# A change to a kernel

A Trainium2 kernel in raw Bass. Each change is traced through the code before it is run; then its result is given, and at the end why.

## The inputs

From the reference program:

~~~python
D_MODEL = 2048
BATCH = 1
SEQ = 256
DEPTH = 1
HEAD_DIM = 128
HA = 8
HA_KV = 2
H_IDX = 16
D_IDX = 64
TOPK_MAX = 256
HB = 8
ROPE_THETA = 500000.0
ROT_A = HEAD_DIM // 4
ROT_IDX = D_IDX // 4
Q_BLOCK = 128
D_FF = -(-8 * D_MODEL // (3 * 256)) * 256
D_PLE = 256
EPS = 1e-6
NEG_INF = float('-inf')
SPLIT_SIZES = (
    HA * HEAD_DIM,
    HA_KV * HEAD_DIM,
    HA_KV * HEAD_DIM,
    H_IDX * D_IDX,
    D_IDX,
    H_IDX,
    HB * HEAD_DIM,
    HB * HEAD_DIM,
    HB * HEAD_DIM,
    HB,
    D_MODEL,
    D_MODEL,
)
N_IN = sum(SPLIT_SIZES)
kernel_name = 'hybrid_dsa_fox_gated_block'
_drawn_inputs = setup_inputs
def setup_inputs(seed: int = 0) -> dict:
    key = jax.random.key(seed)
    ks = jax.random.split(key, 17)
    f32 = jnp.float32
    def normal(k, shape, fan_in):
        return jax.random.normal(k, shape, f32) * fan_in ** -0.5
    def gain(k, shape):
        return 1.0 + 0.05 * jax.random.normal(k, shape, f32)
    wa = HA * HEAD_DIM
    wb = HB * HEAD_DIM
    return {
        'x': jax.random.normal(ks[0], (BATCH, SEQ, D_MODEL), f32),
        'p': jax.random.normal(ks[1], (DEPTH, BATCH, SEQ, D_PLE), f32),
        'positions': jnp.broadcast_to(jnp.arange(SEQ, dtype=jnp.int32), (BATCH, SEQ)),
        'g_mix': gain(ks[2], (DEPTH, D_MODEL)),
        'w_in': normal(ks[3], (DEPTH, D_MODEL, N_IN), D_MODEL),
        'b_f': 1.0 + 0.5 * jax.random.normal(ks[4], (DEPTH, HB), f32),
        'w_o_a': normal(ks[5], (DEPTH, wa, D_MODEL), wa),
        'w_o_b': normal(ks[6], (DEPTH, wb, D_MODEL), wb),
        'w_out': normal(ks[7], (DEPTH, D_MODEL, D_MODEL), D_MODEL),
        'g_ffn': gain(ks[8], (DEPTH, D_MODEL)),
        'w_ffn_gate': normal(ks[9], (DEPTH, D_MODEL, D_FF), D_MODEL),
        'w_ffn_up': normal(ks[10], (DEPTH, D_MODEL, D_FF), D_MODEL),
        'w_ffn_down': normal(ks[11], (DEPTH, D_FF, D_MODEL), D_FF),
        'g_ple': gain(ks[12], (DEPTH, D_MODEL)),
        'w_ple_gate': normal(ks[13], (DEPTH, D_MODEL, D_MODEL), D_MODEL),
        'w_ple_proj': normal(ks[14], (DEPTH, D_PLE, D_MODEL), D_PLE),
        'g_final': gain(ks[15], (D_MODEL,)),
    }
def setup_inputs(seed=0):
    import zlib
    import numpy as np
    out = dict(_drawn_inputs(seed))
    spreads = {}
    factors = {'g_ple': 7.262}
    for name, (base, spread) in spreads.items():
        noise = np.random.default_rng([zlib.crc32(name.encode()), seed]).standard_normal(out[name].shape)
        drawn = base * np.exp(spread * noise) if base else spread * noise
        out[name] = jnp.asarray(drawn.astype(out[name].dtype))
    for name, factor in factors.items():
        out[name] = (out[name] * factor).astype(out[name].dtype)
    return out
~~~

## The kernel

This version passes the check below. Parts that the changes do not touch are left out, as marked.

~~~python
import concourse.bass as bass
from concourse import mybir
F32 = mybir.dt.float32
F32R = mybir.dt.float32r
I32 = mybir.dt.int32
ALU = mybir.AluOpType
ACT = mybir.ActivationFunctionType
AX_X = mybir.AxisListType.X
ds = bass.ds
P = 128
D_MODEL, TOK, D_FF, D_PLE = 2048, 256, 5632, 256
HA, HA_KV, H_IDX, D_IDX, HB, HEAD = 8, 2, 16, 64, 8, 128
# ... lines 13 to 15 left out
KT = D_MODEL // P
KT_O = HA * HEAD // P
KT_FF = D_FF // P
KT_PLE = D_PLE // P
GROUP = 256
SLOTS = 4
KC = 4
CHUNK = KC * GROUP
SCALE = HEAD ** -0.5
# ... lines 25 to 31 stand in the diff
AT_KA = AT_QA + HA * HEAD
AT_VA = AT_KA + HA_KV * HEAD
AT_QI = AT_VA + HA_KV * HEAD
AT_KI = AT_QI + H_IDX * D_IDX
# ... lines 36 to 38 left out
AT_VB = AT_KB + HB * HEAD
AT_FB = AT_VB + HB * HEAD
AT_GA = AT_FB + HB
AT_GB = AT_GA + D_MODEL
U_SMALL = 0
U_QI = U_SMALL + 1
U_QB = U_QI + 4
# ... lines 46 to 54 left out
U_FFN = U_OUT + 8
N_FFN = D_FF // GROUP
U_DOWN = U_FFN + 2 * N_FFN
U_PROJ = U_DOWN + 3 * 8
U_PLE = U_PROJ + 1
# ... lines 60 to 70 stand in the diff
        self.eng, self.sem, self.fixed, self.moving = eng, sem, 0, 0
    def step(self, ins):
# ... lines 73 to 83 stand in the diff
    p_rows = p[0, 0].rearrange("(b q) n -> q b n", q=P)
# ... lines 85 to 91 left out
    def sb(name, kb, shape, dt=F32):
        return nc.alloc_sbuf_tensor_at(name, [P, *shape], dt, offset=base + int(kb * 1024))
    res = sb("res", 0, [KT, TOK])
    heads_o = sb("heads_o", 16, [KT, 2 * TOK], F32R)
    xg = sb("xg", 16, [KT, 2 * TOK], F32R)
    hn = sb("hn", 48, [KT, 2 * TOK], F32R)
# ... lines 98 to 100 left out
    q_idx = sb("q_idx", 80, [KT_O, TOK])
    rope = sb("rope", 104, [4, 2 * TOK])
# ... lines 103 to 106 left out
    kib = sb("kib", 99, [2 * TOK])
    junk = sb("junk", 64, [2, D_MODEL])
    x_tok = sb("x_tok", 112, [2, D_MODEL])
# ... lines 110 to 115 stand in the diff
    ws = sb("ws", 136, [SLOTS, CHUNK])
    hs = sb("hs", 152, [SLOTS, CHUNK], F32R)
    ls = sb("ls", 168, [SLOTS, CHUNK], F32R)
    lo = sb("lo", 184, [2, 2 * TOK])
    s_a = sb("s_a", 188, [2 * TOK])
    s_b = sb("s_b", 190, [2 * TOK])
# ... lines 122 to 125 left out
    sel = sb("sel", 198, [CAT])
# ... lines 127 to 133 left out
    sq_sum = sb("sq_sum", 198, [2 * TOK])
    rms = sb("rms", 200, [2 * TOK])
    ident = sb("ident", 202.5, [P])
    ones = sb("ones", 203, [P])
    neg_id = sb("neg_id", 203.5, [P])
    c_cat = sb("c_cat", 204, [CAT])
    gains = sb("gains", 205.5, [4 * KT])
    w_tok = sb("w_tok", 205.75, [2, H_IDX])
    c_tok = sb("c_tok", 205.875, [2, HB])
    top8 = sb("top8", 205.9375, [2, 8])
    neg_max = sb("neg_max", 206, [2])
    sums = sb("sums", 206 + 1 / 32, [2])
    rsum = sb("rsum", 206 + 2 / 32, [2])
    r_tok = sb("r_tok", 206 + 3 / 32, [4])
    eps = sb("eps", 206 + 4 / 32, [1])
    half_pi = sb("half_pi", 206 + 5 / 32, [1])
    bias_f = sb("bias_f", 206 + 6 / 32, [1])
    rope_c = sb("rope_c", 206 + 7 / 32, [4])
    sq = sb("sq", 206.25, [TOK])
# ... lines 153 to 165 stand in the diff
    lo_ready, combined = S("lo_ready"), S("combined")
    consts, ring_zero = S("consts"), S("ring_zero")
    pool_step, dve_step, act_step = S("pool_step"), S("dve_step"), S("act_step")
    angles, rope_sin = S("angles"), S("rope_sin")
# ... lines 170 to 176 stand in the diff
    staged, v_staged, rope_done = S("staged"), S("v_staged"), S("rope_done")
    dots_done, relu_done, idx_done = S("dots_done"), S("relu_done"), S("idx_done")
# ... lines 179 to 183 left out
    x_new, xg_high, xg_ready, sq_done = S("x_new"), S("xg_high"), S("xg_ready"), S("sq_done")
    ms_done, ms_sqrt, rms_ready = S("ms_done"), S("ms_sqrt"), S("rms_ready")
# ... lines 186 to 192 stand in the diff
    def _(sp):
        for b in range(2):
            sp.dma_start(x_tok[:, b, :], x_rows[:, b, :]).then_inc(x_loaded[b], 16)
        def slot_free(u, j):
            sp.wait_ge(l_split, 4 * (u - 1) + j + 1)
# ... lines 198 to 208 stand in the diff
                for j in range(SLOTS):
# ... lines 210 to 235 left out
        for j in range(SLOTS):
            slot_free(U_PROJ, j)
# ... lines 238 to 244 stand in the diff
    @block.gpsimd
    def _(pool):
# ... lines 247 to 254 stand in the diff
        pool.memset(kib[:, :], 0.0).then_inc(consts, 1)
# ... lines 256 to 263 left out
        for at in (0, CAT - P):
# ... lines 265 to 270 stand in the diff
            pool.tensor_copy(q_st[:, :], q_idx[:, ds(e, 1), :]).then_inc(staged, 1)
# ... lines 272 to 279 left out
        pool.wait_ge(combined, U_VB)
        with pool.Fori(0, HB) as h:
            stage_head(h, h, h, U_VB + 4)
# ... lines 283 to 293 stand in the diff
                even, odd = res[:, ds(i * 2 + 2, 1), :], res[:, ds(i * 2 + 3, 1), :]
                chain.step(pool.tensor_tensor(sq[:, :], even, even, ALU.mult))
# ... lines 296 to 316 stand in the diff
            act.wait_ge(chunk_used, 4 * (u_done + 1) if when is None else when)
# ... lines 318 to 329 stand in the diff
        act.wait_ge(x_squares, 2)
# ... lines 331 to 374 stand in the diff
                    step = step0 + e + i * 2
# ... lines 376 to 413 left out
        with act.Fori(0, 4) as i:
# ... lines 415 to 425 stand in the diff
                act.wait_ge(mix_s, 1 + e + i * 2)
                act.activation(mixed[:, ds((e + i * 2) * 2, 2), 0:TOK],
                               s_a[:, :].rearrange("p (m n) -> p m n", m=2), ACT.Copy).then_inc(mix_high, 1)
        def new_x(n, gain):
            act.wait_ge(x_new, n + 1)
            tile = (n - (0 if gain == KT else 8)) * 2
            for m in range(2):
                act.activation(xg[:, ds(tile + m, 1), 0:TOK], res[:, ds(tile + m, 1), :], ACT.Copy,
                               scale=gains[:, ds(tile + (gain + m), 1)]).then_inc(xg_high, 1)
# ... lines 435 to 441 left out
        act.activation(p_cols[:, :, 0:TOK], side[:, 2, :].rearrange("p (m n) -> p m n", m=2), ACT.Copy).then_inc(p_high, 1)
# ... lines 443 to 451 stand in the diff
            act.activation(silu_g[:, :], s_a[:, :], ACT.Silu).then_inc(ffg_silu, 1)
            for j in range(SLOTS):
                split_high(u + 2, j)
            take_lo(u + 1, None, (U_FFN + 1) % 2)
# ... lines 456 to 481 stand in the diff
            if not last:
# ... lines 483 to 485 left out
                take_fin(n - 1)
# ... lines 487 to 492 stand in the diff
                               scale=gains[:, ds(n * 2 + (3 * KT + m), 1)]).then_inc(fin_ready, 1)
# ... lines 494 to 497 left out
        ple_unit(0, 0, first=True)
# ... lines 499 to 503 left out
        ple_unit(3, 1, last=True)
# ... lines 505 to 510 stand in the diff
        def split_low(u, j, n=CHUNK):
            dve.wait_ge(h_split, 4 * u + j + 1)
            dve.tensor_tensor(ls[:, j, 0:n], ws[:, j, 0:n], hs[:, j, 0:n].bitcast(F32), ALU.subtract).then_inc(l_split, 1)
        def two(t):
            return t.rearrange("p (m n) -> p m n", m=2)
        def combine(dst, g, pair, lo_count, scale=1.0, tables=False):
            dve.wait_ge(lo_ready, lo_count)
            ins = dve.scalar_tensor_tensor(dst, acc[:, 2 * pair:2 * pair + 2, 0:TOK], scale, two(lo[:, pair, :]),
                                           ALU.mult, ALU.add)
            ins.then_inc(combined, 1)
# ... lines 521 to 551 stand in the diff
        two_pi = 6.283185307179586
        parts = (6.28125, 0.0019350051879882812, 3.0199159819568e-07)
        rounder = 12582912.0
        for k, quarter in enumerate((0.25, 0.0)):
# ... lines 556 to 565 left out
            if k == 0:
# ... lines 567 to 572 stand in the diff
        for at, col in ((1, 3), (3, 1)):
# ... lines 574 to 602 stand in the diff
            chain.step(dve.tensor_tensor(s_b[rows, :], s_b[rows, :], rope[rows, table + 1, :], ALU.mult))
# ... lines 604 to 619 stand in the diff
                chain.enter(i, 6)
# ... lines 621 to 721 left out
        with dve.Fori(0, 4) as i:
            chain.enter(i, 6)
            for e in range(2):
# ... lines 725 to 740 left out
                dve.tensor_tensor(mixed[:, ds(n * 2, 2), TOK:2 * TOK], two(s_a[:, :]),
                                  mixed[:, ds(n * 2, 2), 0:TOK].bitcast(F32), ALU.subtract).then_inc(mix_ready, 1)
# ... lines 743 to 751 stand in the diff
                                         gains[:, ds(tile + (gain + m), 1)], xg[:, ds(tile + m, 1), 0:TOK].bitcast(F32),
                                         ALU.mult, ALU.subtract).then_inc(xg_ready, 1)
# ... lines 754 to 761 left out
        dve.tensor_tensor(p_cols[:, :, TOK:2 * TOK], two(side[:, 2, :]), p_cols[:, :, 0:TOK].bitcast(F32),
# ... lines 763 to 778 stand in the diff
            for j in range(SLOTS):
# ... lines 780 to 783 left out
            dve.tensor_tensor(s_b[:, :], s_b[:, :], silu_g[:, :], ALU.mult).then_inc(ff_s, 1)
            dve.wait_ge(ff_high, 1 + i)
# ... lines 786 to 814 stand in the diff
                for j in range(SLOTS):
                    split_low(U_PLE + 1 + n, j)
            combine(two(s_a[:, :]), G_PLE + n, (G_PLE + e) % 2, LO_PLE + 1 + n)
            dve.tensor_tensor(s_a[:, :], s_a[:, :], rms[:, :], ALU.mult).then_inc(pg_s, 1)
# ... lines 819 to 824 stand in the diff
            ple_unit(i, 1)
        chain.leave(3)
# ... lines 827 to 838 stand in the diff
            pe.wait_ge(combined, g - 1)
        def consume(u, j, bank, banks, tiles, src, first, last, width=GROUP, col=0, signal=True, wait=True):
# ... lines 841 to 858 left out
        def unit(u, g, src, pair, between=None, needs=None):
            if not isinstance(g, int) or g >= 2:
                bank_free(g)
            for j in range(SLOTS):
                if needs is not None:
                    pe.wait_ge(needs[0], needs[1](j))
                consume(u, j, 2 * pair, 2, range(KC * j, KC * j + KC), src, j == 0, j == 3)
                if between is not None and j == between[0]:
                    between[1]()
        pe.wait_ge(gains_loaded, 4 * 16)
        pe.wait_ge(consts, 10)
        pe.transpose(side[:, 0, 0:4 * KT], gain_rows[0:4 * KT, :], ident[0:4 * KT, 0:4 * KT]).then_inc(gain_t, 1)
        def x_transposes(t):
            if t >= 4:
# ... lines 873 to 879 stand in the diff
            pe.wait_ge(x_loaded[b], 16)
# ... lines 881 to 883 left out
        for b in range(2):
            mm = pe.matmul(side[:, 1, b * P:(b + 1) * P], ones[:, :], diag[:, b, :], start=True, stop=True)
# ... lines 886 to 899 stand in the diff
            pe.wait_ge(f_c, 1)
# ... lines 901 to 909 stand in the diff
            keys = kib[:, :].rearrange("p (h n) -> p h n", h=2)
# ... lines 911 to 962 left out
                    def between():
                        probs_by_key(head0 + h)
                        if not (last and e == 1):
                            scores(head0 + h + 1, forget)
# ... lines 967 to 978 left out
        def merge_units(i, first=False):
# ... lines 980 to 988 left out
        merge_units(0, first=True)
# ... lines 990 to 1002 left out
        def mean_squares(n):
            pe.wait_ge(sq_done, 8 * n)
            pe.matmul(side[:, 0, 0:TOK], ones[:, :], sq_sum[:, 0:TOK], start=True, stop=False)
            pe.matmul(side[:, 0, 0:TOK], ones[:, :], sq_sum[:, TOK:2 * TOK], start=False, stop=True).then_inc(ms_done, 1)
        def ffn_pair(i, first=False):
            for e in range(2):
# ... lines 1009 to 1015 stand in the diff
        def down_groups(i, first=False):
# ... lines 1017 to 1025 left out
        down_groups(0, first=True)
        with pe.Fori(1, 4) as i:
            down_groups(i)
# ... lines 1029 to 1037 stand in the diff
                pe.wait_ge(fin_read, n)
            for b in range(2):
                for m in range(2):
                    mm = pe.transpose(side[:, 1, b * TOK + m * P:b * TOK + (m + 1) * P], fin[:, par, m, b * P:(b + 1) * P], ident[:, :])
            mm.then_inc(fin_t, 1)
        def ple_unit(i, e, first=False):
# ... lines 1044 to 1062 stand in the diff
    rows = np.zeros((P, 4), np.float32)
    def frequencies(half):
        return np.float32(THETA) ** (-np.arange(half, dtype=np.float32) / np.float32(half))
    for rot, col, starts in ((ROT_A, 0, (0,)), (ROT_IDX, 2, (0, D_IDX))):
        half = rot // 2
        for at in starts:
# ... lines 1069 to 1088 left out
~~~

## The check

Each version is built for the chip and then run in the instruction-level simulator with its race detector on. The run must end, and the outputs must be finite and agree with the reference within bounds. A version can fail by a data race, a semaphore race, a deadlock, NaN or inf, wrong values, a read of memory that it has not written, or a refusal by the build. The simulator fills memory that was never written with NaN and refuses most reads of bytes that still belong to an earlier tile. The race detector takes semaphore waits and drains, with what follows from them, as order. Queue order serves between TensorE's matmuls and transposes, except in the row-tile case below; on another engine it does not order a compute instruction's write after an earlier compute instruction's read, whatever the distance. It also counts as data races, when nothing orders them, two engines on one PSUM bank and 32-partition quadrant, reads included; two matmuls from different row tiles of one tiling mode into one bank and quadrant; and two Pool instructions in which different Q7 cores both read or both write the same 16 partitions, the cores being counted from each operand's start partition. A wait on an engine's compute instruction covers its earlier compute instructions. Most reads of SBUF or PSUM bytes last written under another tensor's name are refused, padding included.

## Change 1, to the kernel above

~~~diff
--- before.py
+++ after.py
@@ -25,7 +25,6 @@
 MASKED = -3.0e38
 TAKEN = -3.4e38
 TAKEN_BELOW = -3.2e38
-F_ROWS = slice(32, 32 + HB)
 FREE = 1
 CAT = P + TOK
 AT_QA = 0
@@ -60,11 +59,15 @@
 U_END = U_PLE + 8
 G_DOWN = U_DOWN
 G_PROJ = G_DOWN + 8
-G_PLE = G_PROJ + SLOTS
+G_PLE = G_PROJ + 2 * SLOTS
+HALVES = (G_PLE % 2, 1 - G_PLE % 2)
 G_END = G_PLE + 8
 DOWN_TILES = [4] * 8 + [3] * 4
 HEADS = HB + HA
-F_ROW = 32
+W_ROW = D_IDX
+F_ROW = 96
+F_ROWS = slice(F_ROW, F_ROW + HB)
+SMALL = KC * P
 STEPS_IDX = H_IDX * D_IDX // P
 class Count:
     def __init__(self, eng, sem):
@@ -73,11 +76,12 @@
         ins.then_inc(self.sem, 1)
         self.fixed += 1
         self.eng.wait_ge(self.sem, self.moving + self.fixed)
-    def enter(self, i, steps):
+    def enter(self, i, steps, first=0):
+        self.fixed -= first * steps
         self.start, self.steps, self.moving = self.fixed, steps, i * steps
-    def leave(self, trips):
+    def leave(self, end):
         assert self.fixed - self.start == self.steps, self.fixed - self.start
-        self.fixed, self.moving = self.start + trips * self.steps, 0
+        self.fixed, self.moving = self.start + end * self.steps, 0
 def hybrid_layer(nc, x, p, positions, g_mix, w_in, b_f, w_o_a, w_o_b, w_out, g_ffn, w_ffn_gate,
                  w_ffn_up, w_ffn_down, g_ple, w_ple_gate, w_ple_proj, g_final, rope_rows, out):
     x_rows = x[0].rearrange("(b q) n -> q b n", q=P)
@@ -110,6 +114,7 @@
     q_cols = sb("q_cols", 112, [8, TOK])
     k_cols = sb("k_cols", 120, [8, TOK])
     v_rows = sb("v_rows", 128, [2, HB * HEAD])
+    lo_ple = sb("lo_ple", 64, [4, 4 * TOK])
     y_ple = sb("y_ple", 48, [KT, TOK])
     out_tok = sb("out_tok", 64, [2, D_MODEL])
     fin = sb("fin", 80, [2, 2, TOK])
@@ -153,13 +158,18 @@
     pos_i = sb("pos_i", 101, [TOK], I32)
     pos_f = sb("pos_f", 102, [TOK])
     gain_rows = sb("gain_rows", 103, [P])
-    diag = sb("diag", 193.5, [2, P])
+    full = sb("full", 80, [2, 2 * TOK])
+    rms_x = sb("rms_x", 84, [2 * TOK])
+    diag = sb("diag", 86, [2, P])
     f_w = sb("f_w", 88, [4, TOK])
     acc = nc.alloc_psum_tensor("acc", [P, 4, 512], F32)
     side = nc.alloc_psum_tensor("side", [P, 4, 512], F32)
+    def x_bank(t):
+        return (acc, side)[t % 4 // 2][:, 2 + t % 2, :]
     S = nc.alloc_semaphore
     x_loaded = [S(f"x_loaded{b}") for b in range(2)]
     gains_loaded = S("gains_loaded")
+    bias_loaded = S("bias_loaded")
     const_loaded, p_loaded, out_stored = S("const_loaded"), S("p_loaded"), S("out_stored")
     w_loaded = [S(f"w_loaded{j}") for j in range(SLOTS)]
     h_split, l_split, chunk_used = S("h_split"), S("l_split"), S("chunk_used")
@@ -170,7 +180,7 @@
     gain_t, gain_ready = S("gain_t"), S("gain_ready")
     x_squares, x_rms, diag_ready, rms_b, rms_sb = map(S, (
         "x_squares", "x_rms", "diag_ready", "rms_b", "rms_sb"))
-    x_t, res_ready, hn_f, hn_high, hn_ready = map(S, ("x_t", "res_ready", "hn_f", "hn_high", "hn_ready"))
+    x_t, res_ready, hn_full, hn_high, hn_ready = map(S, ("x_t", "res_ready", "hn_full", "hn_high", "hn_ready"))
     f_z, f_e, f_l, f_c, small_t, small_ready, c_t = map(S, (
         "f_z", "f_e", "f_l", "f_c", "small_t", "small_ready", "c_t"))
     small_s = S("small_s")
@@ -186,7 +196,8 @@
     p_t, p_high, p_ready = S("p_t"), S("p_high"), S("p_ready")
     ffg_s, ffg_silu, ff_s, ff_high, ff_ready = map(S, ("ffg_s", "ffg_silu", "ff_s", "ff_high", "ff_ready"))
     pg_s, pg_sig, fin_ready, fin_t, fin_read = map(S, ("pg_s", "pg_sig", "fin_ready", "fin_t", "fin_read"))
-    tok_done, tok_sqrt, tok_ready, y_ready = map(S, ("tok_done", "tok_sqrt", "tok_ready", "y_ready"))
+    tok_done, tok_sqrt, tok_ready, last_sq = map(S, ("tok_done", "tok_sqrt", "tok_ready", "last_sq"))
+    y_ready_0, y_ready_1 = S("y_ready_0"), S("y_ready_1")
     block = nc.Block()
     block.__enter__()
     @block.sync
@@ -198,11 +209,11 @@
         def load(j, src, n=CHUNK):
             parts = src.shape[1]
             sp.dma_start(ws[:, j, 0:n].rearrange("p (t n) -> p t n", t=parts), src).then_inc(w_loaded[j], 16)
-        sp.wait_ge(ring_zero, 1)
+        sp.wait_ge(ring_zero, SLOTS)
         for j in range(SLOTS):
-            slot = ws[:, j, :].rearrange("p (t n) -> p t n", t=KC)
+            slot = ws[:, j, 0:SMALL].rearrange("p (t n) -> p t n", t=KC)
             rows = win_t[:, KC * j:KC * j + KC, :]
-            for at, col, n in ((0, AT_KI, D_IDX), (D_IDX, AT_KI, D_IDX + H_IDX), (P + F_ROW, AT_FB, HB)):
+            for at, col, n in ((0, AT_KI, D_IDX + H_IDX), (F_ROW, AT_FB, HB)):
                 sp.dma_start(slot[:, :, at:at + n], rows[:, :, col:col + n]).then_inc(w_loaded[j], 16)
         def columns(u0, units, w, col0):
             with sp.Fori(0, units) as i:
@@ -238,7 +249,7 @@
             load(j, wpp_t[:, :, 2 * GROUP * j:2 * GROUP * (j + 1)])
         columns(U_PLE, 8, wpg_t, 0)
         for n in range(4):
-            sp.wait_ge(y_ready, n + 1)
+            sp.wait_ge((y_ready_0, y_ready_1)[n % 2], n // 2 + 1)
             half = slice(D_MODEL // 2 * (n // 2), D_MODEL // 2 * (n // 2 + 1))
             sp.dma_start(out_rows[:, n % 2, half], out_tok[:, n % 2, half]).then_inc(out_stored, 16)
         sp.wait_ge(out_stored, 4 * 16)
@@ -247,8 +258,9 @@
         chain = Count(pool, pool_step)
         for sem in (dots_done, idx_done, relu_done, qk_done, pv_done, prob_ready, pt_ready, o_ready):
             pool.sem_inc(sem, FREE)
-        ring = ws[:, :, :].rearrange("p s (t n) -> p (s t) n", n=GROUP)
-        pool.memset(ring[:, :, P:GROUP], 0.0).then_inc(ring_zero, 1)
+        for j in range(SLOTS):
+            slot = ws[:, j, 0:SMALL].rearrange("p (t n) -> p t n", t=KC)
+            pool.memset(slot[:, :, W_ROW + H_IDX:P], 0.0).then_inc(ring_zero, 1)
         pool.memset(ones[:, :], 1.0).then_inc(consts, 1)
         pool.memset(eps[:, :], EPS).then_inc(consts, 1)
         pool.memset(c_cat[:, :], 0.0).then_inc(consts, 1)
@@ -265,6 +277,13 @@
             tri = mask[:, at:at + P]
             pool.affine_select(out=tri, in_=tri, compare_op=ALU.is_ge, fill=MASKED, base=0,
                                pattern=[[-1, P]], channel_multiplier=1).then_inc(consts, 1)
+        pool.wait_ge(rms_sb, 2)
+        for t in range(KT // 2):
+            pool.wait_ge(res_ready, t + 1)
+            if t >= 2:
+                pool.wait_ge(hn_ready, 2 * t - 2)
+            pool.tensor_tensor(full[:, t % 2, :], res[:, 2 * t:2 * t + 2, :].rearrange("p m n -> p (m n)"), rms_x[:, :],
+                               ALU.mult).then_inc(hn_full, 1)
         pool.wait_ge(rope_done, 4)
         with pool.Fori(0, STEPS_IDX) as e:
             pool.wait_ge(dots_done, FREE + e)
@@ -283,11 +302,11 @@
         pool.wait_ge(rope_done, 9)
         with pool.Fori(0, HA) as h:
             stage_head(HB + h, h, h // (HA // HA_KV), U_VA + 1)
-        def square_sums(n0):
+        def square_sums(n0, groups=8):
             pool.wait_ge(x_new, n0 + 1)
             chain.step(pool.tensor_tensor(sq_sum[:, 0:TOK], res[:, 0, :], res[:, 0, :], ALU.mult))
             pool.tensor_tensor(sq_sum[:, TOK:2 * TOK], res[:, 1, :], res[:, 1, :], ALU.mult).then_inc(sq_done, 1)
-            with pool.Fori(0, 7) as i:
+            with pool.Fori(0, groups - 1) as i:
                 chain.enter(i, 3)
                 pool.wait_ge(sq_done, n0 + 1 + i)
                 pool.wait_ge(x_new, n0 + 2 + i)
@@ -296,21 +315,21 @@
                 chain.step(pool.tensor_tensor(sq_sum[:, 0:TOK], sq_sum[:, 0:TOK], sq[:, :], ALU.add))
                 chain.step(pool.tensor_tensor(sq[:, :], odd, odd, ALU.mult))
                 pool.tensor_tensor(sq_sum[:, TOK:2 * TOK], sq_sum[:, TOK:2 * TOK], sq[:, :], ALU.add).then_inc(sq_done, 1)
-            chain.leave(7)
+            chain.leave(groups - 1)
         pool.wait_ge(o_ready, FREE + HEADS)
         square_sums(0)
         pool.wait_ge(ms_done, 1)
         square_sums(8)
         pool.wait_ge(ms_done, 2)
-        square_sums(16)
+        square_sums(16, 7)
     @block.scalar
     def _(act):
         chain = Count(act, act_step)
         def split_high(u, j, n=CHUNK, first=False):
             if first:
-                act.wait_ge(w_loaded[j], 3 * 16)
+                act.wait_ge(w_loaded[j], 2 * 16)
             else:
-                act.wait_ge(w_loaded[j], 3 * 16 + 16 * u)
+                act.wait_ge(w_loaded[j], 2 * 16 + 16 * u)
                 act.wait_ge(chunk_used, 4 * (u - 1) + j + 1)
             act.activation(hs[:, j, 0:n], ws[:, j, 0:n], ACT.Copy).then_inc(h_split, 1)
         def take_lo(u_done, g, pair, scale=1.0, bank=acc, dst=None, when=None):
@@ -318,12 +337,14 @@
             dst = lo[:, pair, :] if dst is None else dst
             act.activation(dst.rearrange("p (m n) -> p m n", m=2), bank[:, 2 * pair:2 * pair + 2, TOK:2 * TOK],
                            ACT.Copy, scale=scale).then_inc(lo_ready, 1)
+        act.dma_start(pos_i[:, :], positions.partition_broadcast(P)).then_inc(const_loaded, 16)
+        act.dma_start(rope_c[:, :], rope_rows).then_inc(const_loaded, 16)
         for n, g in enumerate((g_mix[0], g_ffn[0], g_ple[0], g_final)):
             act.dma_start(gain_rows[n * KT:(n + 1) * KT, :], g.rearrange("(t q) -> t q", q=P)).then_inc(gains_loaded, 16)
-        act.dma_start(pos_i[:, :], positions.partition_broadcast(P)).then_inc(const_loaded, 16)
-        act.dma_start(rope_c[:, :], rope_rows).then_inc(const_loaded, 16)
-        act.dma_start(bias_f[F_ROWS, :], b_f[0].rearrange("(h o) -> h o", o=1)).then_inc(const_loaded, 16)
+        act.dma_start(bias_f[F_ROWS, :], b_f[0].rearrange("(h o) -> h o", o=1)).then_inc(bias_loaded, 16)
         act.wait_ge(consts, 10)
+        act.activation(neg_max[:, 0:1], eps[:, 0:1], ACT.Sqrt).then_inc(act_step, 1)
+        chain.fixed += 1
         for b in range(2):
             act.wait_ge(x_loaded[b], 16)
             act.activation(junk[:, b, :], x_tok[:, b, :], ACT.Square, accum_out=r_tok[:, b:b + 1]).then_inc(x_squares, 1)
@@ -331,44 +352,55 @@
         act.activation(r_tok[:, 2:4], r_tok[:, 0:2], ACT.Sqrt, bias=eps[:, 0:1], scale=1.0 / D_MODEL).then_inc(x_rms, 1)
         act.wait_ge(gain_t, 1)
         act.activation(gains[:, :], side[:, 0, 0:4 * KT], ACT.Copy).then_inc(gain_ready, 1)
+        act.wait_ge(gain_ready, 1)
         for t in range(KT // 2 + 1):
             if t < KT // 2:
                 act.wait_ge(x_t, t + 1)
-                act.activation(res[:, 2 * t:2 * t + 2, :].rearrange("p m n -> p (m n)"), acc[:, t % 4, :],
+                act.activation(res[:, 2 * t:2 * t + 2, :].rearrange("p m n -> p (m n)"), x_bank(t),
                                ACT.Copy).then_inc(res_ready, 1)
             if t == 0:
                 act.wait_ge(rms_b, 1)
-                act.activation(s_b[:, 0:TOK], side[:, 1, 0:TOK], ACT.Copy).then_inc(rms_sb, 1)
+                for m in range(2):
+                    act.activation(rms_x[:, m * TOK:(m + 1) * TOK], side[:, 1, 0:TOK], ACT.Copy).then_inc(rms_sb, 1)
             if t % 2 == 0 and t < 2 * SLOTS:
-                split_high(0, t // 2, first=True)
+                split_high(0, t // 2, SMALL, first=True)
             if t > 0:
-                act.wait_ge(hn_f, t)
-                act.activation(hn[:, 2 * t - 2:2 * t, 0:TOK],
-                               (s_a, lo[:, 0, :])[(t - 1) % 2][:, 0:2 * TOK].rearrange("p (m n) -> p m n", m=2),
-                               ACT.Copy).then_inc(hn_high, 1)
-        split_high(1, 0)
+                act.wait_ge(hn_full, t)
+                for m in range(2):
+                    k = 2 * t - 2 + m
+                    act.activation(hn[:, k, 0:TOK], full[:, (t - 1) % 2, m * TOK:(m + 1) * TOK], ACT.Copy,
+                                   scale=gains[:, k:k + 1]).then_inc(hn_high, 1)
+        for j in range(SLOTS):
+            split_high(1, j)
         act.wait_ge(angles, 1)
         for k in range(4):
             at = (0, 2, 1, 3)[k]
             for d in range(2):
                 act.activation(rope[:, at, d * TOK:(d + 1) * TOK], ang_r[:, k, :], ACT.Sin).then_inc(rope_sin, 1)
-        for j in range(1, SLOTS):
-            split_high(1, j)
-        take_lo(U_SMALL, 0, 0)
+        act.wait_ge(chunk_used, SLOTS)
+        act.activation(lo[:, 0, 0:TOK], acc[:, 0, TOK:2 * TOK], ACT.Copy).then_inc(lo_ready, 1)
+        split_high(2, 0)
         act.wait_ge(f_z, 1)
         act.activation(f_w[F_ROWS, 1, :], f_w[F_ROWS, 0, :], ACT.Abs).then_inc(act_step, 1)
         chain.fixed += 1
         act.wait_ge(act_step, chain.fixed)
         act.activation(f_w[F_ROWS, 2, :], f_w[F_ROWS, 1, :], ACT.Exp, scale=-1.0).then_inc(f_e, 1)
+        split_high(2, 1)
         act.wait_ge(f_l, 1)
         act.activation(f_w[F_ROWS, 1, :], f_w[F_ROWS, 3, :], ACT.Ln).then_inc(f_e, 1)
+        split_high(2, 2)
+        split_high(2, 3)
+        take_lo(U_QI, None, U_QI % 2)
+        for u in range(U_QI + 1, U_QB):
+            for j in range(SLOTS):
+                split_high(u + 1, j)
+            take_lo(u, None, u % 2)
         def plain_units(u0, units, scale=1.0):
             with act.Fori(0, units // 2) as i:
                 for e in range(2):
                     for j in range(SLOTS):
                         split_high(u0 + e + 1 + i * 2, j)
                     take_lo(u0 + e + i * 2, None, (u0 + e) % 2, scale)
-        plain_units(U_QI, 4)
         def indexer_units(u0, scale, step0):
             with act.Fori(0, 2) as i:
                 for e in range(2):
@@ -415,11 +447,13 @@
             for e in range(2):
                 u = U_WO + e + i * 2
                 both = gates[:, :, ds((e + i * 2) * 2, 2), :]
+                split_high(u + 1, 0)
+                split_high(u + 1, 1)
                 act.wait_ge(combined, U_WO)
                 for b in range(2):
                     act.activation(both[:, b], both[:, b], ACT.Sigmoid).then_inc(gate_ready, 1)
-                for j in range(SLOTS):
-                    split_high(u + 1, j)
+                split_high(u + 1, 2)
+                split_high(u + 1, 3)
                 pair = (U_WO + e) % 2
                 take_lo(u, None, pair)
                 take_lo(u, None, pair, 1.0, side, lo_b[:, pair, :])
@@ -443,9 +477,11 @@
         def root(n):
             act.wait_ge(ms_done, n)
             act.activation(sq[:, :], side[:, 0, 0:TOK], ACT.Sqrt, bias=eps[:, 0:1], scale=1.0 / D_MODEL).then_inc(ms_sqrt, 1)
-        def ffn_pair(i, last=False):
+        def ffn_pair(i, first=False):
             u = U_FFN + i * 2
             for j in range(SLOTS):
+                if first and j == 3:
+                    root(1)
                 split_high(u + 1, j)
             take_lo(u, None, U_FFN % 2)
             act.wait_ge(ffg_s, 1 + i)
@@ -456,26 +492,35 @@
             act.wait_ge(ff_s, 1 + i)
             act.activation(ff[:, ds(i * 2, 2), 0:TOK], s_b[:, :].rearrange("p (m n) -> p m n", m=2),
                            ACT.Copy).then_inc(ff_high, 1)
-        root(1)
-        with act.Fori(0, N_FFN) as i:
+        ffn_pair(0, first=True)
+        with act.Fori(1, N_FFN) as i:
             ffn_pair(i)
-        with act.Fori(0, 4) as i:
-            for e in range(2):
-                u = U_DOWN + 3 * e + i * 6
-                for j in range(SLOTS):
-                    split_high(u + 1, j)
-                for j in range(SLOTS):
-                    split_high(u + 2, j, 3 * GROUP)
-                for j in range(SLOTS):
-                    split_high(u + 3, j)
-                take_lo(u + 2, None, (G_DOWN + e) % 2)
-                new_x(8 + e + i * 2, 2 * KT)
+        def proj_lo(c):
+            act.wait_ge(chunk_used, 4 * U_PROJ + c + 1)
+            for m in HALVES:
+                act.activation(lo_ple[:, c, 2 * m * TOK:2 * (m + 1) * TOK].rearrange("p (m n) -> p m n", m=2),
+                               (side, acc)[c % 2][:, 2 * m:2 * m + 2, TOK:2 * TOK], ACT.Copy).then_inc(lo_ready, 1)
+        def down_group(i, e, last=False):
+            u = U_DOWN + 3 * e + i * 6
+            for j in range(SLOTS):
+                split_high(u + 1, j)
+            for j in range(SLOTS):
+                split_high(u + 2, j, 3 * GROUP)
+            for j in range(SLOTS):
+                split_high(u + 3, j)
+            take_lo(u + 2, None, (G_DOWN + e) % 2)
+            if last:
+                proj_lo(0)
+            new_x(8 + e + i * 2, 2 * KT)
+        with act.Fori(0, 3) as i:
+            down_group(i, 0)
+            down_group(i, 1)
+        down_group(3, 0)
+        down_group(3, 1, last=True)
         for c in range(SLOTS):
+            if c > 0:
+                proj_lo(c)
             split_high(U_PLE, c)
-            act.wait_ge(chunk_used, 4 * U_PROJ + c + 1)
-            act.wait_ge(combined, G_PROJ + c)
-            act.activation(lo[:, :, :].rearrange("p a (m n) -> p (a m) n", m=2), (side, acc)[c % 2][:, :, TOK:2 * TOK],
-                           ACT.Copy).then_inc(lo_ready, 1)
         root(2)
         def ple_unit(i, e, first=False, last=False):
             n = e + i * 2
@@ -487,6 +532,8 @@
             take_lo(U_PLE + n, None, (G_PLE + e) % 2)
             act.wait_ge(pg_s, n + 1)
             act.activation(s_b[:, :], s_a[:, :], ACT.Sigmoid).then_inc(pg_sig, 1)
+            if last:
+                act.activation(neg_max[:, 0:1], eps[:, 0:1], ACT.Sqrt).then_inc(act_step, 1)
             act.wait_ge(x_new, 17 + n)
             for m in range(2):
                 act.activation(fin[:, e, m, :], res[:, ds(n * 2 + m, 1), :], ACT.Copy,
@@ -505,6 +552,11 @@
         take_fin(7)
         act.wait_ge(tok_done, 1)
         act.activation(r_tok[:, 2:4], side[:, 2, 0:2], ACT.Sqrt, bias=eps[:, 0:1], scale=1.0 / D_MODEL).then_inc(tok_sqrt, 1)
+        act.wait_ge(tok_ready, 1)
+        act.wait_ge(fin_read, 8)
+        for n in range(2):
+            half = slice(D_MODEL // 2 * n, D_MODEL // 2 * (n + 1))
+            act.activation(out_tok[:, 1, half], out_tok[:, 1, half], ACT.Copy, scale=r_tok[:, 1:2]).then_inc(y_ready_1, 1)
     @block.vector
     def _(dve):
         chain = Count(dve, dve_step)
@@ -521,31 +573,7 @@
             if tables:
                 dve.wait_ge(rope_sin, 10)
             dve.wait_ge(combined, g + 1)
-        dve.wait_ge(x_rms, 1)
-        chain.step(dve.reciprocal(r_tok[:, 0:2], r_tok[:, 2:4]))
-        for b in range(2):
-            dve.tensor_scalar(diag[:, b, :], ident[:, :], r_tok[:, b:b + 1], None, ALU.mult).then_inc(diag_ready, 1)
-        dve.wait_ge(rms_sb, 1)
-        dve.wait_ge(gain_ready, 1)
-        for t in range(KT // 2 + 1):
-            if t < KT // 2:
-                dve.wait_ge(res_ready, t + 1)
-                full = (s_a, lo[:, 0, :])[t % 2]
-                if t >= 2:
-                    dve.wait_ge(hn_ready, t - 1)
-                for m in range(2):
-                    k = 2 * t + m
-                    dve.scalar_tensor_tensor(full[:, m * TOK:(m + 1) * TOK], res[:, k, :], gains[:, k:k + 1], s_b[:, 0:TOK],
-                                             ALU.mult, ALU.mult).then_inc(*((hn_f, 1) if m else (dve_step, 1)))
-                chain.fixed += 1
-            if t > 0:
-                full = (s_a, lo[:, 0, :])[(t - 1) % 2]
-                dve.wait_ge(hn_high, t)
-                dve.tensor_tensor(hn[:, 2 * t - 2:2 * t, TOK:2 * TOK], two(full[:, 0:2 * TOK]),
-                                  hn[:, 2 * t - 2:2 * t, 0:TOK].bitcast(F32), ALU.subtract).then_inc(hn_ready, 1)
-            if t % 2 == 0 and t < 2 * SLOTS:
-                split_low(0, t // 2)
-        dve.wait_ge(const_loaded, 3 * 16)
+        dve.wait_ge(const_loaded, 2 * 16)
         chain.step(dve.tensor_copy(pos_f[:, :], pos_i[:, :]))
         for k, col in enumerate((2, 0)):
             chain.step(dve.tensor_scalar(ang[:, k, :], pos_f[:, :], rope_c[:, col:col + 1], None, ALU.mult))
@@ -567,6 +595,20 @@
                 chain.step(ins)
             else:
                 ins.then_inc(angles, 1)
+        dve.wait_ge(x_rms, 1)
+        chain.step(dve.reciprocal(r_tok[:, 0:2], r_tok[:, 2:4]))
+        for b in range(2):
+            dve.tensor_scalar(diag[:, b, :], ident[:, :], r_tok[:, b:b + 1], None, ALU.mult).then_inc(diag_ready, 1)
+        dve.wait_ge(gain_ready, 1)
+        for t in range(KT // 2):
+            if t % 2 == 0:
+                split_low(0, t // 2, SMALL)
+            dve.wait_ge(hn_full, t + 1)
+            for m in range(2):
+                k = 2 * t + m
+                dve.wait_ge(hn_high, k + 1)
+                dve.scalar_tensor_tensor(hn[:, k, TOK:2 * TOK], full[:, t % 2, m * TOK:(m + 1) * TOK], gains[:, k:k + 1],
+                                         hn[:, k, 0:TOK].bitcast(F32), ALU.mult, ALU.subtract).then_inc(hn_ready, 1)
         for j in range(SLOTS):
             split_low(1, j)
         dve.wait_ge(rope_sin, 8)
@@ -574,29 +616,34 @@
             dve.tensor_scalar(rope[:, at, :], rope[:, at, :], rope_c[:, col:col + 1], None, ALU.mult).then_inc(rope_sin, 1)
         swap_idx = [8 + i if i < 8 else i - 8 if i < 16 else i for i in range(32)]
         swap_a = [(i + 16) % 32 for i in range(32)]
-        combine(two(s_a[:, :]), 0, 0, 1)
+        dve.wait_ge(lo_ready, 1)
+        dve.tensor_tensor(s_a[:, 0:TOK], acc[:, 0, 0:TOK], lo[:, 0, 0:TOK], ALU.add).then_inc(combined, 1)
+        dve.wait_ge(combined, 1)
+        dve.wait_ge(bias_loaded, 16)
+        dve.tensor_scalar(f_w[F_ROWS, 0, :], s_a[F_ROWS, 0:TOK], bias_f[F_ROWS, 0:1], None, ALU.add).then_inc(f_z, 1)
         dve.wait_ge(rope_sin, 10)
-        chain.step(dve.stream_shuffle(s_b[:, 0:TOK], s_a[:, 0:TOK], swap_idx))
-        chain.step(dve.tensor_tensor(s_b[:, 0:TOK], s_b[:, 0:TOK], rope[:, 1, 0:TOK], ALU.mult))
-        chain.step(dve.tensor_tensor(s_b[:, TOK:2 * TOK], s_a[:, 0:TOK], rope[:, 0, 0:TOK], ALU.mult))
+        k_rows = slice(0, D_IDX)
+        chain.step(dve.stream_shuffle(s_b[k_rows, 0:TOK], s_a[k_rows, 0:TOK], swap_idx))
+        chain.step(dve.tensor_tensor(s_b[k_rows, 0:TOK], s_b[k_rows, 0:TOK], rope[k_rows, 1, 0:TOK], ALU.mult))
+        chain.step(dve.tensor_tensor(s_b[k_rows, TOK:2 * TOK], s_a[k_rows, 0:TOK], rope[k_rows, 0, 0:TOK], ALU.mult))
         for m in range(2):
-            half = slice(64 * m, 64 * m + 64)
-            dve.tensor_tensor(kib[half, m * TOK:(m + 1) * TOK], s_b[half, 0:TOK], s_b[half, TOK:2 * TOK],
-                              ALU.add).then_inc(small_s, 1)
-        dve.tensor_scalar(f_w[F_ROWS, 0, :], s_a[F_ROWS, TOK:2 * TOK], bias_f[F_ROWS, 0:1], None, ALU.add).then_inc(f_z, 1)
-        dve.wait_ge(f_e, 1)
-        dve.tensor_scalar(f_w[F_ROWS, 3, :], f_w[F_ROWS, 2, :], 1.0, None, ALU.add).then_inc(f_l, 1)
-        dve.wait_ge(f_e, 2)
-        chain.step(dve.scalar_tensor_tensor(f_w[F_ROWS, 2, :], f_w[F_ROWS, 0, :], 0.0, f_w[F_ROWS, 1, :], ALU.min, ALU.subtract))
-        chain.step(dve.memset(f_w[F_ROWS, 3, :], 1.0))
-        chain.step(dve.tensor_tensor_scan(c_cat[F_ROWS, P:CAT], f_w[F_ROWS, 3, :], f_w[F_ROWS, 2, :], 0.0, ALU.mult, ALU.add))
-        dve.tensor_copy(c_cat[F_ROWS, 0:P], c_cat[F_ROWS, P:2 * P]).then_inc(f_c, 1)
-        dve.wait_ge(f_c, 1)
-        dve.wait_ge(small_t, 1)
-        for b in range(2):
-            chain.step(dve.tensor_scalar(w_tok[:, b, :], side[:, 2, b * P:b * P + H_IDX],
-                                         H_IDX ** -0.5 * D_IDX ** -0.5, None, ALU.mult))
-        chain.step(dve.memset(sel[:, :], 0.0))
+            dve.tensor_tensor(kib[D_IDX * m:D_IDX * (m + 1), m * TOK:(m + 1) * TOK], s_b[k_rows, 0:TOK],
+                              s_b[k_rows, TOK:2 * TOK], ALU.add).then_inc(small_s, 1)
+        def forget_exp():
+            dve.wait_ge(f_e, 1)
+            dve.tensor_scalar(f_w[F_ROWS, 3, :], f_w[F_ROWS, 2, :], 1.0, None, ALU.add).then_inc(f_l, 1)
+        def forget_sums():
+            dve.wait_ge(f_e, 2)
+            chain.step(dve.scalar_tensor_tensor(f_w[F_ROWS, 2, :], f_w[F_ROWS, 0, :], 0.0, f_w[F_ROWS, 1, :], ALU.min, ALU.subtract))
+            chain.step(dve.memset(f_w[F_ROWS, 3, :], 1.0))
+            chain.step(dve.tensor_tensor_scan(c_cat[F_ROWS, P:CAT], f_w[F_ROWS, 3, :], f_w[F_ROWS, 2, :], 0.0, ALU.mult, ALU.add))
+            dve.tensor_copy(c_cat[F_ROWS, 0:P], c_cat[F_ROWS, P:2 * P]).then_inc(f_c, 1)
+        def index_weights():
+            dve.wait_ge(small_t, 1)
+            for b in range(2):
+                chain.step(dve.tensor_scalar(w_tok[:, b, :], side[:, 2, b * P + W_ROW:b * P + W_ROW + H_IDX],
+                                             H_IDX ** -0.5 * D_IDX ** -0.5, None, ALU.mult))
+            chain.step(dve.memset(sel[:, :], 0.0))
         def rotate(dst, t, table, swap, mask_rows):
             rows = slice(0, mask_rows)
             chain.step(dve.stream_shuffle(s_b[rows, :], t[rows, :], swap))
@@ -604,16 +651,20 @@
             chain.step(dve.tensor_tensor(t[rows, :], t[rows, :], rope[rows, table, :], ALU.mult))
             dve.tensor_tensor(dst[rows], two(t[rows, :]), two(s_b[rows, :]), ALU.add).then_inc(rope_done, 1)
         dve.wait_ge(small_s, 2)
-        with dve.Fori(0, 2) as i:
-            chain.enter(i, 6)
-            for e in range(2):
-                g = U_QI + e + i * 2
-                for j in range(SLOTS):
-                    split_low(g + 1, j)
-                combine(two(s_a[:, :]), g, (U_QI + e) % 2, g + 1, tables=True)
-                rotate(q_idx[:, ds((e + i * 2) * 2, 2), :], s_a, 0, swap_idx, P)
-                dve.wait_ge(rope_done, 1 + e + i * 2)
-        chain.leave(2)
+        for n in range(4):
+            g = U_QI + n
+            for j in range(SLOTS):
+                split_low(g + 1, j)
+                if n == 0 and j == 0:
+                    forget_exp()
+            if n == 0:
+                index_weights()
+            if n == 1:
+                forget_sums()
+            combine(two(s_a[:, :]), g, g % 2, g + 1)
+            rotate(q_idx[:, 2 * n:2 * n + 2, :], s_a, 0, swap_idx, P)
+            dve.wait_ge(rope_done, 1 + n)
+        dve.wait_ge(f_c, 1)
         cats = (slice(0, P), slice(P, CAT))
         def indexer_units(u0, dst, scale, step0):
             with dve.Fori(0, 2) as i:
@@ -743,9 +794,11 @@
                 dve.wait_ge(mix_ready, n + 1)
         chain.leave(4)
         LO_OUT = U_OUT - 5 + 8
-        def new_x(n, n0, gain):
+        def new_x(n, n0, gain, between=None):
             tile = (n - n0) * 2
             dve.tensor_tensor(res[:, ds(tile, 2), :], two(s_a[:, :]), res[:, ds(tile, 2), :], ALU.add).then_inc(x_new, 1)
+            if between is not None:
+                between()
             dve.wait_ge(xg_high, 2 * n + 2)
             for m in range(2):
                 dve.scalar_tensor_tensor(xg[:, ds(tile + m, 1), TOK:2 * TOK], res[:, ds(tile + m, 1), :],
@@ -763,16 +816,17 @@
                           ALU.subtract).then_inc(p_ready, 1)
         def reciprocal_rms(n):
             dve.wait_ge(ms_sqrt, n)
-            for d in range(2):
-                dve.reciprocal(rms[:, d * TOK:(d + 1) * TOK], sq[:, :]).then_inc(rms_ready, 1)
+            dve.reciprocal(rms[:, 0:TOK], sq[:, :]).then_inc(rms_ready, 1)
+            dve.wait_ge(rms_ready, 2 * n - 1)
+            dve.tensor_copy(rms[:, TOK:2 * TOK], rms[:, 0:TOK]).then_inc(rms_ready, 1)
             dve.wait_ge(rms_ready, 2 * n)
-        reciprocal_rms(1)
         LO_FFN = LO_OUT + 8
         dve.wait_ge(x_new, 8)
-        with dve.Fori(0, N_FFN) as i:
-            chain.enter(i, 1)
+        def ffn_pair(i, first=False):
             g = U_FFN + i * 2
             for j in range(SLOTS):
+                if first and j == 3:
+                    reciprocal_rms(1)
                 split_low(g + 1, j)
             combine(two(s_a[:, :]), g, U_FFN % 2, LO_FFN + 1 + i * 2)
             dve.tensor_tensor(s_a[:, :], s_a[:, :], rms[:, :], ALU.mult).then_inc(ffg_s, 1)
@@ -786,29 +840,41 @@
             dve.tensor_tensor(ff[:, ds(i * 2, 2), TOK:2 * TOK], two(s_b[:, :]), ff[:, ds(i * 2, 2), 0:TOK].bitcast(F32),
                               ALU.subtract).then_inc(ff_ready, 1)
             dve.wait_ge(ff_ready, 1 + i)
+        ffn_pair(0, first=True)
+        with dve.Fori(1, N_FFN) as i:
+            chain.enter(i, 1, first=1)
+            ffn_pair(i)
         chain.leave(N_FFN)
         LO_DOWN = LO_FFN + 2 * N_FFN
-        with dve.Fori(0, 4) as i:
-            for e in range(2):
-                u = U_DOWN + 3 * e + i * 6
-                n = e + i * 2
-                for j in range(SLOTS):
-                    split_low(u + 1, j)
-                for j in range(SLOTS):
-                    split_low(u + 2, j, 3 * GROUP)
-                for j in range(SLOTS):
-                    split_low(u + 3, j)
-                combine(two(s_a[:, :]), G_DOWN + n, (G_DOWN + e) % 2, LO_DOWN + 1 + n)
-                new_x(8 + n, 8, 2 * KT)
         LO_PROJ = LO_DOWN + 8
+        def proj_chunk(c):
+            for at, m in enumerate(HALVES):
+                dve.wait_ge(lo_ready, LO_PROJ + 2 * c + at + 1)
+                dve.tensor_tensor(y_ple[:, 4 * c + 2 * m:4 * c + 2 * m + 2, :], (side, acc)[c % 2][:, 2 * m:2 * m + 2, 0:TOK],
+                                  two(lo_ple[:, c, 2 * m * TOK:2 * (m + 1) * TOK]), ALU.add).then_inc(combined, 1)
+        def down_group(i, e, last=False):
+            u = U_DOWN + 3 * e + i * 6
+            n = e + i * 2
+            for j in range(SLOTS):
+                split_low(u + 1, j)
+            for j in range(SLOTS):
+                split_low(u + 2, j, 3 * GROUP)
+            for j in range(SLOTS):
+                split_low(u + 3, j)
+            combine(two(s_a[:, :]), G_DOWN + n, (G_DOWN + e) % 2, LO_DOWN + 1 + n)
+            new_x(8 + n, 8, 2 * KT, between=(lambda: proj_chunk(0)) if last else None)
+        with dve.Fori(0, 3) as i:
+            down_group(i, 0)
+            down_group(i, 1)
+        down_group(3, 0)
+        down_group(3, 1, last=True)
         dve.wait_ge(x_new, 16)
         for c in range(SLOTS):
+            if c > 0:
+                proj_chunk(c)
             split_low(U_PLE, c)
-            dve.wait_ge(lo_ready, LO_PROJ + 1 + c)
-            dve.tensor_tensor(y_ple[:, 4 * c:4 * c + 4, :], (side, acc)[c % 2][:, :, 0:TOK],
-                              lo[:, :, :].rearrange("p a (m n) -> p (a m) n", m=2), ALU.add).then_inc(combined, 1)
         reciprocal_rms(2)
-        LO_PLE = LO_PROJ + SLOTS
+        LO_PLE = LO_PROJ + 2 * SLOTS
         def ple_unit(i, e, last=False):
             n = e + i * 2
             if not last:
@@ -819,6 +885,10 @@
             dve.wait_ge(pg_sig, n + 1)
             chain.step(dve.tensor_tensor(two(s_b[:, :]), two(s_b[:, :]), y_ple[:, ds(n * 2, 2), :], ALU.mult))
             dve.tensor_tensor(res[:, ds(n * 2, 2), :], two(s_b[:, :]), res[:, ds(n * 2, 2), :], ALU.add).then_inc(x_new, 1)
+            if last:
+                dve.wait_ge(x_new, 17 + n)
+                dve.tensor_tensor(two(s_a[:, :]), res[:, 2 * n:2 * n + 2, :], res[:, 2 * n:2 * n + 2, :],
+                                  ALU.mult).then_inc(last_sq, 1)
         with dve.Fori(0, 3) as i:
             chain.enter(i, 2)
             ple_unit(i, 0)
@@ -827,12 +897,12 @@
         ple_unit(3, 0)
         ple_unit(3, 1, last=True)
         dve.wait_ge(tok_sqrt, 1)
-        chain.step(dve.reciprocal(r_tok[:, 0:2], r_tok[:, 2:4]))
+        dve.reciprocal(r_tok[:, 0:2], r_tok[:, 2:4]).then_inc(tok_ready, 1)
+        dve.wait_ge(tok_ready, 1)
         dve.wait_ge(fin_read, 8)
-        for n in range(4):
-            half = slice(D_MODEL // 2 * (n // 2), D_MODEL // 2 * (n // 2 + 1))
-            dve.tensor_scalar(out_tok[:, n % 2, half], out_tok[:, n % 2, half], r_tok[:, n % 2:n % 2 + 1], None,
-                              ALU.mult).then_inc(y_ready, 1)
+        for n in range(2):
+            half = slice(D_MODEL // 2 * n, D_MODEL // 2 * (n + 1))
+            dve.tensor_scalar(out_tok[:, 0, half], out_tok[:, 0, half], r_tok[:, 0:1], None, ALU.mult).then_inc(y_ready_0, 1)
     @block.tensor
     def _(pe):
         def bank_free(g):
@@ -873,7 +943,7 @@
                 pe.wait_ge(res_ready, t - 3)
             for m in range(2):
                 for b in range(2):
-                    mm = pe.transpose(acc[:, t % 4, m * TOK + b * P:m * TOK + (b + 1) * P],
+                    mm = pe.transpose(x_bank(t)[:, m * TOK + b * P:m * TOK + (b + 1) * P],
                                       x_tok[:, b, (2 * t + m) * P:(2 * t + m + 1) * P], ident[:, :])
             mm.then_inc(x_t, 1)
         for b in range(2):
@@ -886,14 +956,14 @@
         mm.then_inc(rms_b, 1)
         for t in range(4, KT // 2):
             x_transposes(t)
+        for j in range(SLOTS):
+            pe.wait_ge(hn_ready, 4 * j + 4)
+            consume(0, j, 0, 1, range(KC * j, KC * j + KC), hn, j == 0, j == 3, width=P)
         pe.wait_ge(res_ready, KT // 2)
-        for j in range(SLOTS):
-            pe.wait_ge(hn_ready, 2 * j + 2)
-            consume(0, j, 0, 2, range(KC * j, KC * j + KC), hn, j == 0, j == 3)
         def small_by_token():
             pe.wait_ge(combined, 1)
             for b in range(2):
-                mm = pe.transpose(side[:, 2, b * P:(b + 1) * P], s_a[:, TOK + b * P:TOK + (b + 1) * P], ident[:, :])
+                mm = pe.transpose(side[:, 2, b * P:(b + 1) * P], s_a[:, b * P:(b + 1) * P], ident[:, :])
             mm.then_inc(small_t, 1)
         unit(U_QI, U_QI, hn, U_QI % 2, between=(1, small_by_token))
         def decay_by_token():
@@ -901,9 +971,8 @@
             for b in range(2):
                 mm = pe.transpose(side[:, 3, b * P:(b + 1) * P], c_cat[:, (1 + b) * P:(2 + b) * P], ident[:, :])
             mm.then_inc(c_t, 1)
-        unit(U_QI + 1, U_QI + 1, hn, (U_QI + 1) % 2, between=(1, decay_by_token))
-        for e in range(2, 4):
-            unit(U_QI + e, U_QI + e, hn, (U_QI + e) % 2)
+        for u in range(U_QI + 1, U_QB):
+            unit(u, u, hn, u % 2, between=(1, decay_by_token) if u == U_QB - 1 else None)
         def dots(step):
             pe.wait_ge(staged, step + 1)
             pe.wait_ge(relu_done, FREE + step * 2)
@@ -1009,7 +1078,7 @@
                 opening = first and e == 0
                 unit(U_FFN + e + i * 2, U_FFN + e + i * 2, xg, (U_FFN + e) % 2,
                      needs=(xg_ready, lambda j: 4 * j + 4) if opening else None,
-                     between=(3, lambda: mean_squares(1)) if opening else None)
+                     between=(2, lambda: mean_squares(1)) if opening else None)
         ffn_pair(0, first=True)
         with pe.Fori(1, N_FFN) as i:
             ffn_pair(i)
@@ -1029,9 +1098,10 @@
         pe.wait_ge(p_ready, 1)
         for c in range(SLOTS):
             if c > 0:
-                pe.wait_ge(combined, G_PROJ + c - 1)
+                pe.wait_ge(combined, G_PROJ + 2 * (c - 1))
             consume(U_PROJ, c, 4 * (1 - c % 2), 4, range(KT_PLE), p_cols, True, True, width=2 * GROUP)
-        pe.wait_ge(combined, G_PLE)
+        pe.wait_ge(combined, G_PLE - 2)
+        mean_squares(2)
         def final_t(n, par):
             pe.wait_ge(fin_ready, 2 * n + 2)
             if not isinstance(n, int) or n > 0:
@@ -1044,19 +1114,21 @@
             n = e + i * 2
             unit(U_PLE + n, G_PLE + n, xg, (G_PLE + e) % 2,
                  needs=(xg_ready, lambda j: 16 + 4 * j + 4) if first else None,
-                 between=(3, (lambda: mean_squares(2)) if first else (lambda: final_t(n - 1, 1 - e))))
+                 between=None if first else (3, lambda: final_t(n - 1, 1 - e)))
         ple_unit(0, 0, first=True)
         ple_unit(0, 1)
         with pe.Fori(1, 4) as i:
             ple_unit(i, 0)
             ple_unit(i, 1)
-        final_t(7, 1)
-        pe.wait_ge(sq_done, 24)
+        pe.wait_ge(sq_done, 23)
+        pe.wait_ge(last_sq, 1)
         for b in range(2):
             for m in range(2):
-                mm = pe.matmul(side[:, 2, b:b + 1], sq_sum[:, m * TOK + b * P:m * TOK + (b + 1) * P], ones[:, 0:1],
-                               start=m == 0, stop=m == 1)
+                for src in (sq_sum, s_a):
+                    mm = pe.matmul(side[:, 2, b:b + 1], src[:, m * TOK + b * P:m * TOK + (b + 1) * P], ones[:, 0:1],
+                                   start=m == 0 and src is sq_sum, stop=m == 1 and src is s_a)
         mm.then_inc(tok_done, 1)
+        final_t(7, 1)
     block.__exit__(None, None, None)
 def rope_constants():
     import numpy as np
~~~

### Trace

1. Hunks in order.
   - Constants: G_PLE = G_PROJ + 8, HALVES, W_ROW 64, F_ROW 96, SMALL 512. `Count.enter` and `leave` change.
   - Tiles: lo_ple (64), full (80), rms_x (84), diag moved to 86. `x_bank` uses acc and side banks 2 and 3.
   - SP: two small DMAs per slot, y_ready split in two.
   - Pool: per-slot memsets, the product `full`, last square group dropped.
   - ACT: loads reordered, dummy Sqrt, hn from full, unit 0 on one bank, splits interleaved, root(1) moved, proj_lo, scaling of half the output.
   - DVE: angles first, hn low part, small unit, unrolled indexer units, proj_chunk, last_sq.
   - PE: banks, waits, mean_squares and the final sums moved.

2. Is every small-slot column written? Per tile, columns 0:80 come from the first DMA, 80:128 from the memset `W_ROW + H_IDX:P`, and 96:104 from the second DMA. SP waits `ring_zero, SLOTS`, so the overlap is ordered. The loads give 32; unit 1 makes 48, matching `2 * 16 + 16 * u`. `split_high` and `split_low` with SMALL touch only 0:512.

3. Banks at the start. t=0..3 go to acc 2, acc 3, side 2, side 3; t=4 waits res_ready 1, t=7 waits 4. Gains use side 0, rms uses side 1, and unit 0 uses acc 0, so ACT copies of x never share its bank. Unit 1 (pair 1, acc 2 and 3) follows `pe.wait_ge(res_ready, KT // 2)`. Unit 2 (pair 0) waits combined 1. The body of `consume` is left out; its width argument already serves 512.

4. Could `full` be overwritten early? Pool at t=2 waits hn_ready 2, at t=7 waits 12; each DVE hn_ready follows `hn_high, k + 1`, so both readers of the slot are done. ACT at t=1 waits hn_full 1, which needs rms_sb 2 and res_ready 1, both emitted at t=0. DVE at t=6 needs h_split 4, which ACT emits before its hn work for t=5. No cycle. PE chunk j waits 4j+4 tiles, the last at 16.

5. q_idx (80..88) overlays full, rms_x and diag. Its first write is rotate at n=0. DVE has by then waited hn_full 8 (Pool's rms_x reads) and hn_high 16 (ACT). Its own full reads return through PE's hn_ready 16, chunk_used 4 and lo_ready 1. PE's diag reads come back through rms_b and rms_sb.

6. Angles now precede any wait on the Pool constants. Printed lines use pos_i and rope_c, covered by `const_loaded, 2 * 16`, whose two DMAs are the only ones on it; bias has bias_loaded. The places of ang and ang_r, and part of the arithmetic, are left out, so no overlap can be asserted.

7. Small unit. DVE adds acc bank 0 after lo_ready 1, when ACT has left the bank. Rows 0:64 are k, 64:80 weights, 96:104 forget; w_tok reads offset 64, agreeing. The second kib add reads partitions 0:64 and writes 64:128. Is that legal? Both inputs start in quadrant 0, so the two-input hazard in the Trainium skill's VectorE page does not arise; that page tracks input and output start quadrants separately, so an output elsewhere is a normal case. The refusal it lists compares the inputs.

8. Deadlock in the interleaving? ACT: split(2,0) needs chunk_used 5, then f_z, Exp, split(2,1) needs 6, f_l, Ln, splits (2,2), (2,3). DVE: split_low(2,0), forget_exp (f_e 1, gives f_l), the other three, then small_t. PE transposes after unit 1's chunk 1, needing combined 1, already given. So chunks 2 and 3 follow and h_split reaches 12. index_weights waits small_t before combine overwrites s_a, and f_z's read of s_a is covered by f_e. f_c is made at n=1; PE wants it only in unit 4.

9. Does root(1) in the middle of unit U_FFN+1's splits stall? PE runs mean_squares(1) after chunk 2 of U_FFN, whose splits already exist. ACT then waits ms_done and makes the fourth split; DVE meets ms_sqrt 1 at the same place. In the count, `first=1` lowers fixed by one, so i=1 waits start+2; leave gives start+22. Agreed.

10. Projection. lo_ple takes 64..80. ff needs 44 × 2 KiB = 88 KiB and so shares this range, but ACT writes only after chunk_used 4*U_PROJ+1, past all the down matmuls. c=0 uses side, c=1 acc after combined G_PROJ, c=2 side after G_PROJ+2, c=3 acc after G_PROJ+4. mean_squares(2) on side 0 waits G_PROJ+6. PLE unit 0 waits G_PLE-1: the first of HALVES, exactly its own pair, is read by then; unit 1 waits G_PLE. lo_ready is LO_PROJ+1..8, then LO_PLE+1. DVE's proj_chunk(0) follows x_new 16, and ACT's proj_lo(0) does not await x_new, so the two form no cycle.

11. The gate hunk moves two splits ahead of the sigmoids. These wait for the next unit's loads and for chunks 0 and 1 of the current unit, whose own splits came earlier. DVE's gate wait is left out; the printed waits form no cycle.

12. Ending. Pool gives sq_done 23 over 16 + 7 groups. DVE squares tile pair 7 into s_a after x_new 24; ACT's read of s_a ended with pg_sig. The four matmuls per b start with sq_sum m=0 and stop with s_a m=1; starting b=1 clears bits, not data, as the Trainium skill's PSUM page says, so column 0 survives. final_t(7) comes later on PE, but last_sq does not need take_fin(7).

13. Can the dummy Sqrt disturb act_step or neg_max? The first adds one and `chain.fixed += 1` matches. The late one has no counted wait after it on the printed lines, and the attention reads of neg_max lie behind many cross-engine waits.

14. Output: ACT waits tok_ready 1 and fin_read 8, and scales b=1; DVE scales b=0. SP takes y_ready_0 1, y_ready_1 1, then 2 and 2. Reciprocal into r_tok 0:2 is complete before either reads it.

15. No fault was found. The riskiest new access is acc being reused by PLE unit 0 while chunk 3's other half is still read; `HALVES` with bank_free's combined g-1 closes it. The remaining doubt is the unseen place of ang. The forecast is a pass.

Verdict before the run: it passes the check (chance of passing: 83 in 100).

### Result

The version passed the check.

## Why change 1 passed

A near version read memory that it had not written, or went out of bounds:

~~~text
RuntimeError: Attempt to read data for sbuf tensor mask_81 (id: 38) accessed memory that's potentially conflicting with
  - full_112 (line 96, 
~~~

From that version to this one:

~~~diff
--- before.py
+++ after.py
@@ -61,4 +61,5 @@
 G_PROJ = G_DOWN + 8
 G_PLE = G_PROJ + 2 * SLOTS
+HALVES = (G_PLE % 2, 1 - G_PLE % 2)
 G_END = G_PLE + 8
 DOWN_TILES = [4] * 8 + [3] * 4
@@ -158,7 +159,7 @@
     pos_f = sb("pos_f", 102, [TOK])
     gain_rows = sb("gain_rows", 103, [P])
-    full = sb("full", 193.5, [2, 2 * TOK])
-    rms_x = sb("rms_x", 197.5, [2 * TOK])
-    diag = sb("diag", 199.5, [2, P])
+    full = sb("full", 80, [2, 2 * TOK])
+    rms_x = sb("rms_x", 84, [2 * TOK])
+    diag = sb("diag", 86, [2, P])
     f_w = sb("f_w", 88, [4, TOK])
     acc = nc.alloc_psum_tensor("acc", [P, 4, 512], F32)
@@ -497,5 +498,5 @@
         def proj_lo(c):
             act.wait_ge(chunk_used, 4 * U_PROJ + c + 1)
-            for m in range(2):
+            for m in HALVES:
                 act.activation(lo_ple[:, c, 2 * m * TOK:2 * (m + 1) * TOK].rearrange("p (m n) -> p m n", m=2),
                                (side, acc)[c % 2][:, 2 * m:2 * m + 2, TOK:2 * TOK], ACT.Copy).then_inc(lo_ready, 1)
@@ -848,6 +849,6 @@
         LO_PROJ = LO_DOWN + 8
         def proj_chunk(c):
-            for m in range(2):
-                dve.wait_ge(lo_ready, LO_PROJ + 2 * c + m + 1)
+            for at, m in enumerate(HALVES):
+                dve.wait_ge(lo_ready, LO_PROJ + 2 * c + at + 1)
                 dve.tensor_tensor(y_ple[:, 4 * c + 2 * m:4 * c + 2 * m + 2, :], (side, acc)[c % 2][:, 2 * m:2 * m + 2, 0:TOK],
                                   two(lo_ple[:, c, 2 * m * TOK:2 * (m + 1) * TOK]), ALU.add).then_inc(combined, 1)
@@ -1100,4 +1101,5 @@
                 pe.wait_ge(combined, G_PROJ + 2 * (c - 1))
             consume(U_PROJ, c, 4 * (1 - c % 2), 4, range(KT_PLE), p_cols, True, True, width=2 * GROUP)
+        pe.wait_ge(combined, G_PLE - 2)
         mean_squares(2)
         def final_t(n, par):
~~~

The near version broke on where `full` lay. It had `full` at 193.5, two rows of `2 * TOK` F32, so 193.5 to 197.5 KiB. Its run refused a read of `mask_81` as conflicting with `full_112`. The mask's address is not printed, but the message shows that it shares bytes with `full`. Pool builds `mask` with `pool.affine_select` and only afterwards writes `full`, so the mask's bytes then belonged to `full` when read. The rule comes from the check: most reads of bytes last written under another tensor's name are refused.

Here `full` is 80 to 84, `rms_x` 84 to 86, `diag` 86 to 87. These lie inside `q_idx` (80 to 88) and below `f_w` at 88. `q_idx` is first written by `rotate` at n = 0, after `dve.wait_ge(hn_full, t + 1)` and `dve.wait_ge(hn_high, k + 1)` have reached 8 and 16, and DVE's own reads return through PE and `lo_ready`.

The other differing lines order PSUM reuse: `HALVES` makes the pair that PLE unit 0 reuses the first one read, and `pe.wait_ge(combined, G_PLE - 2)` puts `mean_squares(2)` after the chunk 2 reads. The near version stopped on the mask, and its message shows nothing about what those lines prevent (not run).

On a chip. No chip run of this version is shown, and a pass in the simulator leaves that open.

The trace in hindsight. The forecast was right. Step 5 judged one side of the new place: it found `full`, `rms_x` and `diag` over `q_idx` and closed the overlap with `hn_full` 8, `hn_high` 16 and the return through PE. Step 10 closed the PSUM side: waits at G_PROJ, G_PROJ+2, G_PROJ+4 and G_PROJ+6 recount correctly, as do 23 for `sq_done` and start+22 for `leave`.

Step 6 rested on left-out lines for `ang` and `ang_r`; step 11 on DVE's left-out gate wait; step 3 on the unprinted body of `consume`. The pass settles these doubts for the simulator. The trace did not ask whether the new place avoids the constants written earlier, such as `mask`, whose address is not printed.

To carry over. When a temporary is placed at a fixed offset over other tensors, check both sides: no tensor written before it and read after it, with no new write of its own in between, may share its bytes, and the temporary's first write and the next owner's first write must each be ordered after the last readers and writers of the owner before.
